# A change to a kernel

A Trainium2 kernel in Tile. Each change is traced through the code before it is run; then its result is given, and at the end why.

## The inputs

From the reference program:

~~~python
D_MODEL = 1024
BATCH = 1
SEQ = 256
DEPTH = 2
A_HEADS = 16
A_KV_HEADS = 4
A_HEAD_DIM = 64
A_REP = A_HEADS // A_KV_HEADS
IDX_HEADS = 8
IDX_DIM = 64
IDX_TOPK_MAX = 256
Q_BLOCK = 128
A_Q = A_HEADS * A_HEAD_DIM
A_KV = A_KV_HEADS * A_HEAD_DIM
A_IN = A_Q + 2 * A_KV + IDX_HEADS * IDX_DIM + IDX_DIM + IDX_HEADS
A_SPLITS = (A_Q, A_Q + A_KV, A_Q + 2 * A_KV, A_Q + 2 * A_KV + IDX_HEADS * IDX_DIM,
            A_Q + 2 * A_KV + IDX_HEADS * IDX_DIM + IDX_DIM)
B_HEADS = 4
B_DK = D_MODEL // 2 // B_HEADS
B_DV = D_MODEL // B_HEADS
B_GATE_RANK = 16
B_GATE_TAU = 16.0
B_CHUNK = 64
B_QK = B_HEADS * B_DK
B_V = B_HEADS * B_DV
B_IN = 2 * B_QK + 2 * B_V + B_GATE_RANK
B_SPLITS = (B_QK, 2 * B_QK, 2 * B_QK + B_V, 2 * B_QK + 2 * B_V)
D_FF = 4 * D_MODEL
ROPE_THETA = 500000.0
ROT_DIM = A_HEAD_DIM // 4
LN_EPS = 1e-5
RMS_EPS = 1e-6
DN_ALPHA = (2 * DEPTH) ** 0.25
DN_BETA = (8 * DEPTH) ** -0.25
N_A_LAYERS = (DEPTH + 1) // 2
N_B_LAYERS = DEPTH // 2
N_MIXERS = 2
def setup_inputs(seed=0):
    out = dict(first_inputs(seed))
    for name, value in second_inputs(seed + 1).items():
        if name != "x":
            out[name + "_2"] = value
    return out
def setup_inputs(seed=0):
    import zlib
    import numpy as np
    out = dict(_drawn_inputs(seed))
    spreads = {}
    factors = {'b_b_a': 7.078,
     'b_g_norm': 8.0,
     'mla_q_norm_2': 8.0,
     'mla_kv_norm_2': 8.0,
     'hgrn_lb_logits_2': 8.0,
     'hgrn_out_norm_2': 5.923}
    for name, (base, spread) in spreads.items():
        noise = np.random.default_rng([zlib.crc32(name.encode()), seed]).standard_normal(out[name].shape)
        drawn = base * np.exp(spread * noise) if base else spread * noise
        out[name] = __import__('jax').numpy.asarray(drawn.astype(out[name].dtype))
    for name, factor in factors.items():
        out[name] = (out[name] * factor).astype(out[name].dtype)
    return out
~~~

## The kernel

This version passes the check below.

~~~python
import math
from contextlib import ExitStack
import concourse.bass as bass
import concourse.tile as tile
from concourse import mybir
from concourse._compat import with_exitstack
from concourse.masks import make_identity
F32 = mybir.dt.float32
F32R = mybir.dt.float32r
I32 = mybir.dt.int32
AF = mybir.ActivationFunctionType
ALU = mybir.AluOpType
P = 128
L = 256
D = 1024
KD = D // P
NEG = -1.0e30
ALPHA = 4.0 ** 0.25
LN_EPS = 1e-5
RMS_EPS = 1e-6
HALVES = (0, 1)
N_RAW = 4
N_W = 16
N_ACT = 14
class Parts:
    def __init__(self, pieces, per, make=None):
        self.pieces, self.per, self.make = pieces, per, make
    def piece(self, k):
        while len(self.pieces) <= k // self.per:
            self.pieces.append(self.make())
        return self.pieces[k // self.per]
    def at(self, k, *idx):
        hi, lo = self.piece(k)
        k %= self.per
        return hi[(slice(None), k) + idx], lo[(slice(None), k) + idx]
    def span(self, k, n, cols):
        hi, lo = self.piece(k)
        k %= self.per
        return hi[:, k:k + n, cols], lo[:, k:k + n, cols]
    def heads(self, e):
        return Parts([tuple(x.rearrange("p k (h e) -> p k h e", e=e) for x in p) for p in self.pieces], self.per)
class Net:
    def __init__(self, ctx, tc, d):
        self.tc, self.nc, self.d = tc, tc.nc, d
        nc = self.nc
        sb = lambda name, bufs: ctx.enter_context(tc.tile_pool(name=name, bufs=bufs))
        self.cp = sb("consts", 1)
        self.raw = sb("raw", N_RAW)
        self.w = sb("w", N_W)
        self.slots = sb("slots", N_ACT)
        self.xtp = sb("xt", 8)
        self.s1 = sb("s1", 6)
        self.sm = sb("sm", 3)
        self.rp = sb("rope", 2)
        self.half = sb("half", 2)
        self.ps = ctx.enter_context(tc.tile_pool(name="ps", bufs=1, space=bass.MemoryType.PSUM))
        self.ident = self.cp.tile([P, P], F32, name="ident")
        make_identity(nc, self.ident)
        self.pending = []
        self.exponent = self.const("exponent", 4)
        nc.gpsimd.memset(self.exponent, -0.5)
    def psum(self, *shape):
        return self.ps.tile([P, *shape], F32, name="ps", tag="ps", bufs=4)
    def pa(self, *shape):
        return self.ps.tile([P, *shape], F32, name="pa", tag="pa", bufs=2)
    def pb(self, *shape):
        return self.ps.tile([P, *shape], F32, name="pb", tag="pb")
    def pc(self, *shape):
        return self.ps.tile([P, *shape], F32, name="pc", tag="pc")
    def a4(self, *shape, dt=F32):
        return self.slots.tile([P, *shape], dt, name="slot", tag="slot")
    def t1(self, *shape, dt=F32):
        return self.s1.tile([P, *shape], dt, name="t1", tag="t1")
    def small(self, tag, *shape, dt=F32):
        return self.sm.tile([P, *shape], dt, name=tag, tag=tag)
    def kb2(self, tag, *shape):
        return self.half.tile([P, *shape], F32, name=tag, tag=tag)
    def const(self, name, *shape, dt=F32):
        return self.cp.tile([P, *shape], dt, name=name)
    def row(self, ap, n=D):
        t = self.t1(n) if n <= L else self.a4(n)
        self.nc.sync.dma_start(t, ap.partition_broadcast(P))
        return t
    def split(self, hi, lo, src):
        self.nc.scalar.activation(hi, src, AF.Copy)
        self.nc.vector.tensor_sub(lo, src, hi.bitcast(F32))
    def loadk(self, ap, k0, k, c0, c):
        per = max(1, min(k, 1024 // c))
        pieces = []
        for o in range(k0, k0 + k, per):
            raw = self.raw.tile([P, per, c], F32, name="raw", tag="raw")
            self.nc.sync.dma_start(raw, ap[o * P:(o + per) * P, c0:c0 + c].rearrange("(k p) f -> p k f", p=P))
            hi, lo = (self.w.tile([P, per, c], F32R, name="w", tag="w") for _ in range(2))
            self.split(hi, lo, raw)
            pieces.append((hi, lo))
        return Parts(pieces, per)
    def new_xt(self):
        return Parts([], 4, lambda: [self.xtp.tile([P, 4, L], F32R, name="xt", tag="xt") for _ in range(2)])
    def mm3(self, out, s, m, start, stop):
        mm = self.nc.tensor.matmul
        mm(out, s[1], m[0], start=start, stop=False)
        mm(out, s[0], m[1], start=False, stop=False)
        mm(out, s[0], m[0], start=False, stop=stop)
    @staticmethod
    def at(parts, k, *idx):
        return parts.at(k, *idx)
    def later(self, fn):
        self.pending.append(fn)
    def flush(self):
        fns, self.pending = self.pending, []
        for fn in fns:
            fn()
    def turned(self, dst, src, t):
        n = src.shape[1] // P
        p = self.psum(n, P)
        for j in range(n):
            self.nc.tensor.transpose(p[:, j], src[:, j * P:j * P + P], self.ident)
        self.nc.scalar.copy(dst[:, :, t * P:t * P + P], p)
    def transposed(self, dst, k0, src, t, psum):
        n = src.shape[1] // P
        p = psum(n, P)
        for k in range(n):
            self.nc.tensor.transpose(p[:, k], src[:, k * P:(k + 1) * P], self.ident)
        dh, dl = dst.span(k0, n, slice(t * P, t * P + P))
        self.split(dh, dl, p)
    def rstd(self, var, n, eps, scale=1.0):
        p = self.nc.gpsimd
        x, y = self.small("rs_x", n), self.small("rs_y", n)
        p.tensor_scalar(x, var, scale, eps, op0=ALU.mult, op1=ALU.add)
        p.tensor_tensor(y, x, self.exponent[:, :n], ALU.pow)
        return y
    def post_norm(self, x, t, banks, g, b, xt):
        v = self.nc.vector
        s = self.a4(D)
        st = self.small("bn", 2, 6)
        for n in range(2):
            c = slice(n * 512, n * 512 + 512)
            v.scalar_tensor_tensor(s[:, c], x[:, c], ALPHA, banks[n], op0=ALU.mult, op1=ALU.add)
            v.bn_stats(st[:, n], s[:, c])
        mv = self.small("mv", 2)
        v.bn_aggr(mv, st)
        r = self.rstd(mv[:, 1:2], 1, LN_EPS)
        for n in range(2):
            c = slice(n * 512, n * 512 + 512)
            v.scalar_tensor_tensor(s[:, c], s[:, c], mv[:, 0:1], g[:, c], op0=ALU.subtract, op1=ALU.mult)
            v.scalar_tensor_tensor(s[:, c], s[:, c], r, b[:, c], op0=ALU.mult, op1=ALU.add)
            if xt is not None:
                self.transposed(xt, 4 * n, s[:, c], t, self.pa)
        return s
    def norm_rows(self, gname, bname, i):
        return self.row(self.d[gname][i:i + 1, :]), self.row(self.d[bname][i:i + 1, :])
    def proj_a(self, xt, w, t, width):
        o = self.psum(width)
        for k in range(KD):
            self.mm3(o, self.at(xt, k, slice(t * P, t * P + P)), self.at(w, k), k == 0, k == KD - 1)
        self.flush()
        return o
    def groups_a(self, xt, w_in, cols, use):
        ws = [self.loadk(w_in, 0, KD, c, 512) for c in cols]
        for t in HALVES:
            for i, w in enumerate(ws):
                use(i, t, self.proj_a(xt, w, t, 512))
    def out_proj(self, yt, w):
        banks = None
        for k0 in (0, 4):
            ws = [self.loadk(w, k, 2, 0, D) for k in (k0, k0 + 2)]
            if banks is None:
                banks = [[self.psum(512) for _ in range(2)] for _ in HALVES]
            for t in HALVES:
                for n in range(2):
                    for k in range(k0, k0 + 4):
                        self.mm3(banks[t][n], self.at(yt, k, slice(t * P, t * P + P)),
                                 self.at(ws[(k - k0) // 2], k % 2, slice(n * 512, n * 512 + 512)),
                                 k == 0, k == KD - 1)
            yield banks
    def out_proj_all(self, yt, w):
        ws = self.loadk(w, 0, KD, 0, D)
        banks = []
        for t in HALVES:
            o = [self.psum(512) for _ in range(2)]
            for n, k in [(n, k) for k in range(KD) for n in range(2)] if t == 0 else \
                    [(n, k) for n in range(2) for k in range(KD)]:
                self.mm3(o[n], self.at(yt, k, slice(t * P, t * P + P)),
                         self.at(ws, k, slice(n * 512, n * 512 + 512)), k == 0, k == KD - 1)
            banks.append(o)
        return banks
    def ffn(self, x, xt, w_up, w_down, act, cols, groups, norm, head, late=3, tail=None):
        hs, wd = {}, {}
        def load(gi):
            def make():
                hh = self.a4(2, 2, L, dt=F32R)
                return hh[:, 0], hh[:, 1]
            hs[gi] = Parts([], 2, make)
            return [self.loadk(w_up, 0, KD, c, 256) for c in cols(gi)]
        def up(gi, ws):
            banks = [self.psum(2, L) for _ in ws]
            for w, p in zip(ws, banks):
                for blk in range(2):
                    for k in range(KD):
                        self.mm3(p[:, blk], self.at(w, k, slice(blk * P, blk * P + P)), self.at(xt, k),
                                 k == 0, k == KD - 1)
            self.split(*hs[gi].span(0, 2, slice(0, L)), act(banks))
        def up_half(gi, ws, t):
            r = act([self.proj_a(xt, w, t, 256) for w in ws])
            self.later(lambda: self.transposed(hs[gi], 0, r, t, self.psum))
        def down(gi, t, ns=range(2)):
            if gi not in wd:
                wd[gi] = self.loadk(w_down, gi * 2, 2, 0, D)
            for n in ns:
                for blk in range(2):
                    self.mm3(acc[t][n], self.at(hs[gi], blk, slice(t * P, t * P + P)),
                             self.at(wd[gi], blk, slice(n * 512, n * 512 + 512)),
                             gi == 0 and blk == 0, gi == groups - 1 and blk == 1)
        ws = [load(gi) for gi in range(head)]
        for t in HALVES:
            for gi in range(head):
                up_half(gi, ws[gi], t)
        self.flush()
        acc = [[self.pa(512), self.pa(512)], [self.pb(512), self.pc(512)]]
        for gi in range(groups):
            if head <= gi + 1 < groups:
                up(gi + 1, load(gi + 1))
            if gi == 4 and tail is not None:
                tail()
            down(gi, 0)
            if gi < groups - late:
                down(gi, 1)
        new = self.new_xt()
        g, b = norm()
        out = [self.post_norm(x[0], 0, acc[0], g, b, new)]
        for n in range(2):
            for gi in range(groups - late, groups):
                down(gi, 1, (n,))
        out.append(self.post_norm(x[1], 1, acc[1], g, b, new))
        return out, new
    def relu2(self, banks):
        r = self.kb2("pr", *banks[0].shape[1:])
        self.nc.scalar.activation(r, banks[0], AF.Relu)
        self.nc.scalar.activation(r, r, AF.Square)
        return r
    def swiglu(self, banks):
        r = self.kb2("pr", *banks[0].shape[1:])
        self.nc.scalar.activation(r, banks[0], AF.Silu)
        self.nc.vector.tensor_mul(r, r, banks[1])
        return r
    def mix_norm(self, x, banks, norm):
        new = self.new_xt()
        g, b = norm
        out = [self.post_norm(x[t], t, banks[t], g, b, new) for t in HALVES]
        return out, new
    def masks(self):
        nc = self.nc
        self.causal = self.const("causal", L)
        nc.gpsimd.memset(self.causal, 0.0)
        nc.gpsimd.affine_select(self.causal[:, P:], self.causal[:, P:], pattern=[[-1, P]],
                                compare_op=ALU.is_ge, fill=NEG, base=0, channel_multiplier=1)
    def trig(self, tables):
        nc = self.nc
        v = nc.vector
        n = sum(dim // 2 for _, _, dim in tables)
        inv = self.t1(n)
        pi = self.const("pos_i", len(tables) * 2, dt=I32)
        pf = self.const("pos_f", len(tables) * 2)
        c = 0
        spans = []
        for i, (pos, theta, dim) in enumerate(tables):
            with nc.allow_non_contiguous_dma("256 positions"):
                nc.sync.dma_start(pi[:, 2 * i:2 * i + 2], pos.rearrange("o (t p) -> p (o t)", p=P))
            for j in range(dim // 2):
                nc.gpsimd.memset(inv[:, c + j:c + j + 1], float(theta ** (-2.0 * j / dim)))
            spans.append((c, dim // 2))
            c += dim // 2
        v.tensor_copy(pf, pi)
        ang = self.t1(2, n)
        for i, (o, h) in enumerate(spans):
            for t in HALVES:
                v.tensor_scalar_mul(ang[:, t, o:o + h], inv[:, o:o + h], pf[:, 2 * i + t:2 * i + t + 1])
        magic = 12582912.0
        k = self.t1(2, n)
        v.tensor_scalar(k, ang, 1.0 / (2.0 * math.pi), magic, op0=ALU.mult, op1=ALU.add)
        v.tensor_scalar_add(k, k, -magic)
        c1 = 6.28125
        c2 = 0.0019350051879882812
        c3 = 2.0 * math.pi - c1 - c2
        for cst in (c1, c2, c3):
            v.scalar_tensor_tensor(ang, k, -cst, ang, op0=ALU.mult, op1=ALU.add)
        top = 3.1415925
        quarter = self.t1(2, n)
        v.tensor_scalar_add(quarter, ang, 0.5 * math.pi)
        v.tensor_scalar(k, quarter, math.pi, 2.0 * math.pi, op0=ALU.is_gt, op1=ALU.mult)
        v.tensor_sub(quarter, quarter, k)
        for z in (ang, quarter):
            v.tensor_scalar(z, z, top, -top, op0=ALU.min, op1=ALU.max)
        out = [(self.const(f"cc{i}", 2, 2 * h), self.const(f"ss{i}", 2, 2 * h)) for i, (_, h) in enumerate(spans)]
        def sines():
            for (o, h), (cc, ss) in zip(spans, out):
                for dst, z, sc in ((cc[:, :, :h], quarter, 1.0), (cc[:, :, h:], quarter, 1.0),
                                   (ss[:, :, :h], ang, -1.0), (ss[:, :, h:], ang, 1.0)):
                    nc.scalar.activation(dst, z[:, :, o:o + h], AF.Sin, scale=sc)
        return out, sines
    def rope(self, x, table, t):
        v = self.nc.vector
        cc, ss = table[0][:, t:t + 1], table[1][:, t:t + 1]
        h, n = x.shape[1], x.shape[2]
        half = n // 2
        y = self.rp.tile([P, h, n], F32, name="rope", tag="rope")
        z = self.rp.tile([P, h, n], F32, name="rope", tag="rope")
        bc = lambda s: s.to_broadcast([P, h, s.shape[2]])
        v.tensor_mul(z[:, :, :half], x[:, :, half:], bc(ss[:, :, :half]))
        v.tensor_mul(z[:, :, half:], x[:, :, :half], bc(ss[:, :, half:]))
        v.tensor_mul(y, x, bc(cc))
        v.tensor_add(x, y, z)
    def attend(self, t, heads, dv, logits, bias, scale, v, ot, k0):
        nc = self.nc
        nk = (t + 1) * P
        per = len(heads)
        batch = min(512 // nk, per // 2)
        den = self.small("den", per)
        acc = self.pc(per, dv)
        order = list(range(0, per, 2)) + list(range(1, per, 2))
        for b0 in range(0, per, batch):
            hs = order[b0:b0 + batch]
            lg = self.pa(batch, nk)
            for i, h in enumerate(hs):
                logits(lg[:, i], heads[h])
            z = self.kb2("z", batch, nk)
            m = self.small("mx", batch)
            for i in range(batch):
                nc.vector.tensor_tensor_reduce(z[:, i], lg[:, i], bias, scale, -3.0e38, ALU.add, ALU.max,
                                               m[:, i:i + 1])
            nm = self.small("nmx", batch)
            nc.vector.tensor_scalar_mul(nm, m, -1.0)
            pt = self.pb(batch, t + 1, P)
            for i, h in enumerate(hs):
                nc.scalar.activation(z[:, i], z[:, i], AF.Exp, bias=nm[:, i:i + 1], accum_out=den[:, h:h + 1])
                for j in range(t + 1):
                    nc.tensor.transpose(pt[:, i, j], z[:, i, j * P:j * P + P], self.ident)
            pts = self.kb2("pt", batch, t + 1, P)
            nc.scalar.copy(pts, pt)
            for i, h in enumerate(hs):
                for j in range(t + 1):
                    nc.tensor.matmul(acc[:, h], pts[:, i, j], v(heads[h], j), start=j == 0, stop=j == t)
        r = self.small("rden", per)
        nc.vector.reciprocal(r, den)
        o = self.kb2("pt", per, dv)
        nc.vector.tensor_mul(o, acc, r.unsqueeze(2).to_broadcast([P, per, dv]))
        self.transposed(ot, k0, o.rearrange("p h d -> p (h d)"), t, self.pb)
    def top_mask(self, t, work, k, bias):
        v = self.nc.vector
        nk = work.shape[2]
        score, cur = work[:, 0], work[:, 0]
        for i in range(k // 8):
            m8 = self.small(f"m8_{t}", 8)
            v.max(m8, cur)
            if i < k // 8 - 1:
                nxt = work[:, 1 + i % 2]
                v.match_replace(nxt, m8, cur, -3.0e38)
                cur = nxt
        thr = m8[:, 7:8]
        eq, run, gt = (work[:, i] for i in (1, 2, 3))
        cnt = self.small(f"cnt_{t}", 1)
        v.tensor_scalar(gt, score, thr, 0.0, op0=ALU.is_gt, op1=ALU.add, accum_out=cnt)
        v.tensor_scalar(eq, score, thr, None, op0=ALU.is_equal)
        v.tensor_tensor_scan(run, eq, eq, cnt, ALU.bypass, ALU.add)
        v.scalar_tensor_tensor(run, run, float(k), eq, op0=ALU.is_le, op1=ALU.mult)
        v.tensor_add(run, run, gt)
        v.tensor_scalar(run, run, -NEG, NEG, op0=ALU.mult, op1=ALU.add)
        v.tensor_add(bias, run, self.causal[:, L - nk:])
    def dsa(self, xt, ci, table):
        nc, v = self.nc, self.nc.vector
        w_in = self.d["a_w_in"][0]
        heads, kvh, dh, ih = 16, 4, 64, 8
        c_iq, c_ik = heads * dh + 2 * kvh * dh, heads * dh + 2 * kvh * dh + ih * dh
        iq = self.a4(2, ih, dh)
        iqt = self.a4(4, L)
        ikw = self.t1(2, 2, dh)
        iw = self.small("iw", 2, ih)
        ikt = self.t1(L)
        def index_queries(t):
            o = self.proj_a(xt, ci, t, 512)
            nc.scalar.copy(iq[:, t], o.rearrange("p (h d) -> p h d", d=dh))
            self.rope(iq[:, t, :, :16], table, t)
            self.later(lambda: self.turned(iqt, iq[:, t].rearrange("p h d -> p (h d)"), t))
        def index_keys():
            n = dh + ih
            o = self.proj_b(xt, cs, 0, n)
            f = self.t1(L)
            nc.scalar.copy(f[:n], o[:n])
            def back():
                p = self.psum(2, n)
                for t in HALVES:
                    nc.tensor.transpose(p[:, t], f[:n, t * P:t * P + P], self.ident[:n, :n])
                for i in range(2):
                    nc.scalar.copy(ikw[:, :, i], p[:, :, :dh])
                nc.scalar.activation(iw, p[:, :, dh:], AF.Copy, scale=ih ** -0.5)
                for t in HALVES:
                    self.rope(ikw[:, t, :, :16], table, t)
                self.later(turn)
            def turn():
                p = self.psum(L)
                for t in HALVES:
                    nc.tensor.transpose(p[:, t * P:t * P + P], ikw[:, t].rearrange("p h d -> p (h d)"), self.ident)
                nc.scalar.copy(ikt, p)
            self.later(back)
        def scores(t):
            nk = (t + 1) * P
            work = self.a4(4, L)[:, :, :nk]
            sc = work[:, 0]
            batch = 512 // nk
            order = list(range(0, ih, 2)) + list(range(1, ih, 2))
            for b0 in range(0, ih, batch):
                hs = order[b0:b0 + batch]
                p = self.pa(batch, nk)
                for i, h in enumerate(hs):
                    r = slice((h % 2) * dh, (h % 2) * dh + dh)
                    nc.tensor.matmul(p[:, i], iqt[r, h // 2, t * P:t * P + P], ikt[r, :nk], start=True, stop=True)
                rl = self.kb2("z", batch, nk)
                nc.scalar.activation(rl, p, AF.Relu, scale=dh ** -0.5)
                for i, h in enumerate(hs):
                    v.scalar_tensor_tensor(sc, rl[:, i], iw[:, t, h:h + 1], sc if h else self.causal[:, L - nk:],
                                           op0=ALU.mult, op1=ALU.add)
            return work
        def keys_values(t):
            o = self.proj_a(xt, ckv, t, 512).rearrange("p (h d) -> p h d", d=dh)
            kd = self.kb2("pr", kvh, 2, dh)
            for i in range(2):
                nc.scalar.copy(kd[:, :, i], o[:, :kvh])
            nc.scalar.copy(val[:, t], o[:, kvh:])
            kd = kd.rearrange("p h two d -> p (h two) d")
            self.rope(kd[:, :, :16], table, t)
            self.later(lambda: self.turned(ktt, kd.rearrange("p h d -> p (h d)"), t))
        def queries(g):
            cq = self.loadk(w_in, 0, KD, g * 512, 512)
            qt = self.a4(4, L)
            def half(t):
                o = self.proj_a(xt, cq, t, 512)
                q = self.kb2("pr", 8, dh)
                nc.scalar.copy(q, o.rearrange("p (h d) -> p h d", d=dh))
                self.rope(q[:, :, :16], table, t)
                self.later(lambda: self.turned(qt, q.rearrange("p h d -> p (h d)"), t))
            for t in HALVES:
                half(t)
            return qt
        def attention(g, qt):
            for t in HALVES:
                nk = (t + 1) * P
                def logits(out, h):
                    r = slice((h % 2) * dh, (h % 2) * dh + dh)
                    nc.tensor.matmul(out, qt[r, h % 8 // 2, t * P:t * P + P], ktt[r, h // 4, :nk],
                                     start=True, stop=True)
                self.attend(t, range(8 * g, 8 * g + 8), dh, logits, bias[t], dh ** -0.5,
                            lambda h, j: val[:, j, h // 4], ot, 4 * g)
        cs = self.loadk(w_in, 0, KD, c_ik, dh + ih)
        index_queries(0)
        index_keys()
        index_queries(1)
        ckv = self.loadk(w_in, 0, KD, heads * dh, 512)
        val = self.a4(2, kvh, dh)
        ktt = self.a4(kvh, L)
        keys_values(0)
        works = [scores(t) for t in HALVES]
        keys_values(1)
        ot = self.new_xt()
        q0 = queries(0)
        self.flush()
        bias = [self.const(f"bias{t}", (t + 1) * P) for t in HALVES]
        for t in HALVES:
            self.top_mask(t, works[t], min(256, L // 4), bias[t])
        attention(0, q0)
        q1 = queries(1)
        self.flush()
        attention(1, q1)
        *_, banks = self.out_proj(ot, self.d["a_w_o"][0])
        return banks
    def level_masks(self):
        nc = self.nc
        self.levels = []
        s = 1
        while s < P:
            m = self.const(f"level{s}", P // 2)
            nc.gpsimd.memset(m, 1.0)
            nb = P // (2 * s)
            v = m.rearrange("p (b s) -> p b s", s=s)
            nc.gpsimd.affine_select(v, v, pattern=[[-2 * s, nb], [0, s]], compare_op=ALU.is_ge, fill=0.0,
                                    base=0, channel_multiplier=1)
            nc.gpsimd.affine_select(v, v, pattern=[[2 * s, nb], [0, s]], compare_op=ALU.is_ge, fill=0.0,
                                    base=s - 1, channel_multiplier=-1)
            self.levels.append((s, m))
            s *= 2
    def recur(self, q, k, a, heads):
        nc, v = self.nc, self.nc.vector
        acc = self.a4(2, heads, P)
        for t in HALVES:
            p = self.pa(heads, P)
            for h in range(heads):
                c = slice(t * P, t * P + P)
                nc.tensor.matmul(p[:, h], k[:, h, c], q[:, h, c], start=True, stop=True)
            v.tensor_mul(acc[:, t], p, self.ident.unsqueeze(1).to_broadcast([P, heads, P]))
        v.tensor_mul(q, q, a)
        flat = lambda x: x.rearrange("p h l -> p (h l)")
        for s, mask in self.levels:
            nb = P // (2 * s)
            ps = []
            for t in HALVES:
                p = self.pa(heads, P // 2)
                for h in range(heads):
                    right = q[:, h, t * P:t * P + P].rearrange("p (b two s) -> p b two s", two=2, s=s)[:, :, 1]
                    nc.tensor.matmul(p[:, h], k[:, h, t * P:t * P + P], right, start=True, stop=True)
                ps.append(p)
            pair = lambda x: flat(x).rearrange("p (b two s) -> p b two s", two=2, s=s)
            n = heads * L // (2 * s)
            pa, pq, pk = pair(a), pair(q), pair(k)
            v.tensor_mul(pq[:, :, 1], pq[:, :, 1], pa[:, :, 0, s - 1:s].to_broadcast([P, n, s]))
            v.tensor_mul(pk[:, :, 0], pk[:, :, 0], pa[:, :, 1, s - 1:s].to_broadcast([P, n, s]))
            v.tensor_mul(pa[:, :, 1, s - 1], pa[:, :, 1, s - 1], pa[:, :, 0, s - 1])
            m = mask.bitcast(I32).unsqueeze(1).to_broadcast([P, heads, P // 2])
            for t in HALVES:
                dst = acc[:, t].rearrange("p h (b two s) -> p h b two s", two=2, s=s)[:, :, :, 1]
                v.copy_predicated(dst, m.rearrange("p h (b s) -> p h b s", s=s),
                                  ps[t].rearrange("p h (b s) -> p h b s", s=s))
        return acc
    def recur_out(self, q, k, acc, heads, dv, val):
        nc = self.nc
        per = 512 // dv
        kn = self.a4(heads, P)
        p = self.pc(heads, P)
        for h in range(heads):
            nc.tensor.transpose(p[:, h], k[:, h, :P], self.ident)
        nc.scalar.copy(kn, p)
        st = self.a4(heads, dv)
        for t in HALVES:
            for h0 in range(0, heads, per):
                o = self.pb(per, dv)
                for i in range(per):
                    h = h0 + i
                    nc.tensor.matmul(o[:, i], acc[:, t, h], val(t, h), start=True, stop=t == 0)
                    if t:
                        nc.tensor.matmul(o[:, i], q[:, h, P:], st[:, h], start=False, stop=True)
                if t == 0:
                    p = self.pc(per, dv)
                    for i in range(per):
                        nc.tensor.matmul(p[:, i], kn[:, h0 + i], val(0, h0 + i), start=True, stop=True)
                    nc.scalar.copy(st[:, h0:h0 + per], p)
                yield t, h0, o
    def gated_norm(self, o, heads, dv, gate):
        nc, v = self.nc, self.nc.vector
        ss = self.small("ss", heads)
        for h in range(heads):
            j = self.t1(L)
            nc.scalar.activation(j[:, :dv], o[:, h], AF.Square, accum_out=ss[:, h:h + 1])
        r = self.rstd(ss, heads, RMS_EPS, 1.0 / dv)
        for h in range(heads):
            v.scalar_tensor_tensor(gate[:, h], o[:, h], r[:, h:h + 1], gate[:, h], op0=ALU.mult, op1=ALU.mult)
    def proj_b(self, xt, w, c, n=P):
        o = self.psum(L)
        for k in range(KD):
            self.mm3(o[:n], self.at(w, k, slice(c, c + n)), self.at(xt, k), k == 0, k == KD - 1)
        self.flush()
        return o
    def proj_b2(self, xt, w):
        o = self.psum(2, L)
        for j in range(2):
            for k in range(KD):
                self.mm3(o[:, j], self.at(w, k, slice(j * P, j * P + P)), self.at(xt, k), k == 0, k == KD - 1)
        self.flush()
        return o
    def gla(self, xt):
        nc, v, d = self.nc, self.nc.vector, self.d
        w_in = d["b_w_in"][0]
        heads, dk, dv, rank = 4, 128, 256, 16
        qk = heads * dk
        g_norm = self.row(d["b_g_norm"][0:1, :], dv)
        val = [self.a4(heads, dv) for _ in HALVES]
        def use_v(i, t, o):
            nc.scalar.copy(val[t][:, 2 * i:2 * i + 2], o.rearrange("p (h d) -> p h d", d=dv))
        self.groups_a(xt, w_in, (2 * qk, 2 * qk + 512), use_v)
        wg = self.loadk(w_in, 0, KD, 2 * qk + 2 * heads * dv, rank)
        o = self.proj_b(xt, wg, 0, rank)
        low = self.t1(L)
        nc.scalar.copy(low[:rank], o[:rank])
        a = self.a4(heads, L)
        e = self.a4(heads, L)
        for h in range(heads):
            z = self.psum(L)
            nc.tensor.matmul(z, self.w_a2[:rank, h * dk:h * dk + dk], low[:rank], start=True, stop=True)
            b = self.cols[:, h:h + 1]
            nc.scalar.activation(e[:, h], z, AF.Abs, bias=b)
            v.tensor_scalar(a[:, h], z, b, 0.0, op0=ALU.add, op1=ALU.min)
        nc.scalar.activation(e, e, AF.Exp, scale=-1.0)
        nc.scalar.activation(e, e, AF.Ln, bias=1.0)
        v.tensor_sub(a, a, e)
        nc.scalar.activation(a, a, AF.Exp, scale=1.0 / 16.0)
        q = self.a4(heads, L)
        k = self.a4(heads, L)
        for dst, c0, sc in ((q, 0, dk ** -0.5), (k, qk, 1.0)):
            for i in range(2):
                w = self.loadk(w_in, 0, KD, c0 + i * 256, 256)
                o = self.proj_b2(xt, w)
                nc.scalar.activation(dst[:, 2 * i:2 * i + 2], o, AF.Copy, scale=sc)
        acc = self.recur(q, k, a, heads)
        gate = [self.a4(heads, dv) for _ in HALVES]
        def use_r(i, t, o):
            gt = gate[t][:, 2 * i:2 * i + 2]
            nc.scalar.activation(gt, o.rearrange("p (h d) -> p h d", d=dv), AF.Silu)
            v.tensor_mul(gt, gt, g_norm.unsqueeze(1).to_broadcast([P, 2, dv]))
        def gates(i):
            self.groups_a(xt, w_in, (2 * qk + heads * dv + 512 * i,), lambda _, t, o: use_r(i, t, o))
        yt = self.new_xt()
        gates(0)
        for i, (t, h0, o) in enumerate(self.recur_out(q, k, acc, heads, dv, lambda t, h: val[t][:, h])):
            y = gate[t][:, h0:h0 + 2]
            if i == 1:
                gates(1)
            self.gated_norm(o, 2, dv, y)
            self.transposed(yt, 2 * h0, y.rearrange("p h d -> p (h d)"), t, self.pc)
        return self.out_proj_all(yt, d["b_w_o"][0])
    def setup_small(self):
        nc, v, d = self.nc, self.nc.vector, self.d
        r = self.t1(P)
        nc.sync.dma_start(r[:4], d["b_b_a"][0].rearrange("(h p) -> h p", p=P))
        nc.sync.dma_start(r[4:20], d["hgrn_lb_logits_2"].rearrange("i (h p) -> (i h) p", p=P))
        p = self.psum(20)
        nc.tensor.transpose(p, r[:20], self.ident[:20, :20])
        self.cols = self.const("cols", 20)
        v.tensor_copy(self.cols, p)
        self.w_a2 = self.const("w_a2", 512)
        nc.sync.dma_start(self.w_a2[:16], d["b_w_a2"][0])
        l0, l1 = self.cols[:, 4:12], self.cols[:, 12:20]
        m = self.small("lb_m", 8)
        v.tensor_max(m, l0, l1)
        e = self.small("lb_e", 2, 8)
        v.tensor_sub(e[:, 0], l0, m)
        v.tensor_sub(e[:, 1], l1, m)
        nc.scalar.activation(e, e, AF.Exp)
        v.tensor_add(m, e[:, 0], e[:, 1])
        v.reciprocal(m, m)
        for i in range(2):
            v.tensor_mul(e[:, i], e[:, i], m)
        self.lb = self.const("lb", 8)
        v.tensor_add(self.lb, e[:, 0], e[:, 1])
        v.tensor_sub(self.lb, self.lb, e[:, 0])
        self.lb1 = self.const("lb1", 8)
        v.tensor_scalar(self.lb1, self.lb, -1.0, 1.0, op0=ALU.mult, op1=ALU.add)
    def hgrn(self, xt):
        nc, v, d = self.nc, self.nc.vector, self.d
        w_in = d["hgrn_w_in_2"][0]
        heads, dk = 4, 128
        norm = self.row(d["hgrn_out_norm_2"][0:1, :])
        def keys(g):
            a, k = self.a4(heads, L), self.a4(heads, L)
            for i in range(2):
                hs = slice(2 * i, 2 * i + 2)
                o = self.proj_b2(xt, self.loadk(w_in, 0, KD, D + g * 512 + i * 256, 256))
                nc.scalar.activation(a[:, hs], o, AF.Sigmoid)
                nc.scalar.activation(k[:, hs], o, AF.Sigmoid, scale=-1.0)
                for h in (2 * i, 2 * i + 1):
                    c = slice(4 * g + h, 4 * g + h + 1)
                    v.tensor_scalar(a[:, h], a[:, h], self.lb1[:, c], self.lb[:, c], op0=ALU.mult, op1=ALU.add)
                    v.tensor_scalar_mul(k[:, h], k[:, h], self.lb1[:, c])
            q = self.a4(heads, L)
            for i in range(2):
                hs = slice(2 * i, 2 * i + 2)
                o = self.proj_b2(xt, self.loadk(w_in, 0, KD, g * 512 + i * 256, 256))
                nc.scalar.activation(q[:, hs], o, AF.Sigmoid)
                v.tensor_mul(q[:, hs], q[:, hs], o)
            return q, k, a
        def values(g):
            val, gate = self.a4(2, heads, dk), self.a4(2, heads, dk)
            n = norm[:, g * 512:g * 512 + 512].rearrange("p (h d) -> p h d", d=dk)
            def use(i, t, o):
                o = o.rearrange("p (h d) -> p h d", d=dk)
                if i == 0:
                    nc.scalar.copy(val[:, t], o)
                else:
                    nc.scalar.activation(gate[:, t], o, AF.Sigmoid)
                    v.tensor_mul(gate[:, t], gate[:, t], o)
                    v.tensor_mul(gate[:, t], gate[:, t], n)
            self.groups_a(xt, w_in, (2 * D + g * 512, 3 * D + g * 512), use)
            return val, gate
        yt = self.new_xt()
        def finish(g, q, k, acc, val, gate):
            for t, _, o in self.recur_out(q, k, acc, heads, dk, lambda t, h: val[:, t, h]):
                self.gated_norm(o, heads, dk, gate[:, t])
                self.transposed(yt, 4 * g, gate[:, t].rearrange("p h d -> p (h d)"), t, self.pc)
        v0 = values(0)
        q0, k0, a0 = keys(0)
        acc0 = self.recur(q0, k0, a0, heads)
        q1, k1, a1 = keys(1)
        finish(0, q0, k0, acc0, *v0)
        acc1 = self.recur(q1, k1, a1, heads)
        v1 = values(1)
        finish(1, q1, k1, acc1, *v1)
        *_, banks = self.out_proj(yt, d["hgrn_w_o_2"][0])
        return banks
    def mla(self, xt, table):
        nc, v, d = self.nc, self.nc.vector, self.d
        heads, nope, rope, dv, r = 8, 128, 64, 128, 256
        w_d = d["mla_w_dqkv_2"][0]
        wc = self.loadk(w_d, 0, KD, 0, 512)
        wr = self.loadk(w_d, 0, KD, 512, rope)
        norms = [self.row(d[n][0:1, :], r) for n in ("mla_q_norm_2", "mla_kv_norm_2")]
        ct = Parts([(self.a4(4, L, dt=F32R), self.a4(4, L, dt=F32R))], 4)
        krt = self.t1(L)
        def latents(t):
            o = self.proj_a(xt, wc, t, 512)
            c = self.kb2("pr", 2, r)
            ss = self.small("ss", 2)
            for i in range(2):
                nc.scalar.activation(c[:, i], o[:, i * r:i * r + r], AF.Square, accum_out=ss[:, i:i + 1])
            rs = self.rstd(ss, 2, RMS_EPS, 1.0 / r)
            for i in range(2):
                v.scalar_tensor_tensor(c[:, i], o[:, i * r:i * r + r], rs[:, i:i + 1], norms[i],
                                       op0=ALU.mult, op1=ALU.mult)
            self.later(lambda: self.transposed(ct, 0, c.rearrange("p i r -> p (i r)"), t, self.psum))
        def rope_key():
            o = self.proj_b(xt, wr, 0, rope)
            f = self.t1(L)
            nc.scalar.copy(f[:rope], o[:rope])
            kr = self.t1(2, 2, rope)
            def back():
                p = self.psum(2, rope)
                for t in HALVES:
                    nc.tensor.transpose(p[:, t], f[:rope, t * P:t * P + P], self.ident[:rope, :rope])
                for i in range(2):
                    nc.scalar.copy(kr[:, :, i], p)
                for t in HALVES:
                    self.rope(kr[:, t], table, t)
                self.later(turn)
            def turn():
                p = self.psum(L)
                for t in HALVES:
                    nc.tensor.transpose(p[:, t * P:t * P + P], kr[:, t].rearrange("p i d -> p (i d)"), self.ident)
                nc.scalar.copy(krt, p)
            self.later(back)
        def two(s, m, c):
            for k in range(2):
                self.mm3(c, s(k), m(k), k == 0, k == 1)
        def heads4(g):
            qrt = self.a4(2, L)
            wq = self.loadk(d["mla_w_uq_2"][0], 0, 2, g * 768, 768).heads(nope + rope)
            wkv = self.loadk(d["mla_w_ukv_2"][0], 0, 2, g * 1024, 1024).heads(nope + dv)
            val = self.a4(2, 4, dv)
            def half(t):
                ts = slice(t * P, t * P + P)
                o = self.psum(4, rope)
                two(lambda k: self.at(ct, k, ts), lambda k: self.at(wq, k, slice(None), slice(nope, None)), o)
                q = self.t1(4, rope)
                nc.scalar.copy(q, o)
                self.rope(q, table, t)
                o = self.psum(4, dv)
                two(lambda k: self.at(ct, 2 + k, ts), lambda k: self.at(wkv, k, slice(None), slice(nope, None)), o)
                nc.scalar.copy(val[:, t], o)
                self.flush()
                self.later(lambda: self.turned(qrt, q.rearrange("p h e -> p (h e)"), t))
            for t in HALVES:
                half(t)
            out = []
            for ww, c0 in ((wq, 0), (wkv, 2)):
                dst = self.a4(4, L)
                out.append(dst)
                for h in range(0, 4, 2):
                    o = self.psum(2, L)
                    for i in range(2):
                        two(lambda k: self.at(ww, k, h + i, slice(0, nope)), lambda k: self.at(ct, c0 + k), o[:, i])
                    nc.scalar.copy(dst[:, h:h + 2], o)
                    self.flush()
            return *out, qrt, val
        def attention(g, qn, kn, qrt, val):
            for t in HALVES:
                nk = (t + 1) * P
                def logits(out, h):
                    rr = slice((h % 2) * rope, (h % 2) * rope + rope)
                    ts = slice(t * P, t * P + P)
                    nc.tensor.matmul(out, qn[:, h, ts], kn[:, h, :nk], start=True, stop=False)
                    nc.tensor.matmul(out, qrt[rr, h // 2, ts], krt[rr, :nk], start=False, stop=True)
                self.attend(t, range(4), dv, logits, self.causal[:, L - nk:], (nope + rope) ** -0.5,
                            lambda h, j: val[:, j, h], ot, 4 * g)
        for t in HALVES:
            latents(t)
        rope_key()
        ot = self.new_xt()
        h0 = heads4(0)
        attention(0, *h0)
        h1 = heads4(1)
        attention(1, *h1)
        *_, banks = self.out_proj(ot, d["mla_w_o_2"][0])
        return banks
    def ple_proj(self, i):
        nc, d = self.nc, self.d
        wp = self.loadk(d["ple_w_proj_2"][i], 0, 2, 0, D)
        pp = self.a4(2, 2, L, dt=F32R)
        pt = Parts([(pp[:, 0], pp[:, 1])], 2)
        pe = []
        for t in HALVES:
            p = self.t1(L)
            nc.sync.dma_start(p, d["p_2"][i, 0, t * P:t * P + P])
            self.transposed(pt, 0, p, t, self.psum)
        for t in HALVES:
            e = self.a4(2, 512)
            for n in range(2):
                o = self.psum(512)
                for k in range(2):
                    self.mm3(o, self.at(pt, k, slice(t * P, t * P + P)),
                             self.at(wp, k, slice(n * 512, n * 512 + 512)), k == 0, k == 1)
                nc.scalar.copy(e[:, n], o)
            pe.append(e)
        return pe
    def ple(self, x, xt, i, pe, last):
        nc, v, d = self.nc, self.nc.vector, self.d
        banks = self.out_proj_all(xt, d["ple_w_gate_2"][i])
        new = None if last else self.new_xt()
        out = []
        for t in HALVES:
            s = self.a4(D)
            width = 256 if last else 512
            for c0 in range(0, D, width):
                n, c, b = c0 // 512, slice(c0, c0 + width), slice(c0 % 512, c0 % 512 + width)
                g = self.kb2("pr", width)
                nc.scalar.activation(g, banks[t][n][:, b], AF.Sigmoid)
                v.tensor_mul(g, g, pe[t][:, n, b])
                v.tensor_add(s[:, c], x[t][:, c], g)
                if last:
                    nc.sync.dma_start(self.out[0, t * P:t * P + P, c], s[:, c])
                else:
                    self.transposed(new, 4 * n, s[:, c], t, self.pa)
            out.append(s)
        return out, new
_INS = [
    "x", "positions", "a_w_in", "a_w_o", "b_w_in", "b_w_a2", "b_b_a", "b_g_norm", "b_w_o", "ln_mix_g", "ln_mix_b",
    "mlp_w_up", "mlp_w_down", "ln_mlp_g", "ln_mlp_b", "p_2", "positions_2", "mla_w_dqkv_2", "mla_q_norm_2",
    "mla_kv_norm_2", "mla_w_uq_2", "mla_w_ukv_2", "mla_w_o_2", "hgrn_w_in_2", "hgrn_lb_logits_2",
    "hgrn_out_norm_2", "hgrn_w_o_2", "ffn_w_in_2", "ffn_w_down_2", "ln_mix_g_2", "ln_mix_b_2", "ln_ffn_g_2",
    "ln_ffn_b_2", "ple_w_proj_2", "ple_w_gate_2",
]
_OUTS = [((1, L, D), "float32")]
@with_exitstack
def kernel_body(ctx: ExitStack, tc: tile.TileContext, d: dict, out: bass.AP):
    net = Net(ctx, tc, d)
    nc = net.nc
    net.out = out
    net.masks()
    x = []
    xt = net.new_xt()
    (rot_a, rot_b), sines = net.trig([(d["positions"], 500000.0, 16), (d["positions_2"], 10000.0, 64)])
    def load_x(t):
        s = net.a4(D)
        for n in range(2):
            c = slice(n * 512, n * 512 + 512)
            nc.sync.dma_start(s[:, c], d["x"][0, t * P:t * P + P, c])
        x.append(s)
    def turn_x(t):
        for n in range(2):
            net.transposed(xt, 4 * n, x[t][:, n * 512:n * 512 + 512], t, net.psum)
    load_x(0)
    with tc.manual_schedule(engines={mybir.EngineType.Activation, mybir.EngineType.DVE}):
        turn_x(0)
        ci = net.loadk(d["a_w_in"][0], 0, KD, D + 512, 512)
    net.later(lambda: turn_x(1))
    net.later(sines)
    load_x(1)
    banks = net.dsa(xt, ci, rot_a)
    x, xt = net.mix_norm(x, banks, net.norm_rows("ln_mix_g", "ln_mix_b", 0))
    net.level_masks()
    net.setup_small()
    f2 = d["ffn_w_down_2"].shape[1]
    pe = []
    def mlp(i):
        return net.ffn(x, xt, d["mlp_w_up"][i], d["mlp_w_down"][i], net.relu2, lambda g: [g * 256], 16,
                       lambda: net.norm_rows("ln_mlp_g", "ln_mlp_b", i), head=3)
    def glu(i):
        return net.ffn(x, xt, d["ffn_w_in_2"][i], d["ffn_w_down_2"][i], net.swiglu,
                       lambda g: [g * 256, f2 + g * 256], f2 // 256,
                       lambda: net.norm_rows("ln_ffn_g_2", "ln_ffn_b_2", i), head=2,
                       tail=lambda: pe.append(net.ple_proj(i)))
    x, xt = mlp(0)
    banks = net.gla(xt)
    x, xt = net.mix_norm(x, banks, net.norm_rows("ln_mix_g", "ln_mix_b", 1))
    x, xt = mlp(1)
    banks = net.mla(xt, rot_b)
    x, xt = net.mix_norm(x, banks, net.norm_rows("ln_mix_g_2", "ln_mix_b_2", 0))
    x, xt = glu(0)
    x, xt = net.ple(x, xt, 0, pe[0], False)
    banks = net.hgrn(xt)
    x, xt = net.mix_norm(x, banks, net.norm_rows("ln_mix_g_2", "ln_mix_b_2", 1))
    x, xt = glu(1)
    net.ple(x, xt, 1, pe[1], True)
def kernel(**inputs):
    import numpy as _np
    import concourse.bacc as _bacc
    import concourse.tile as _tile
    from concourse import mybir as _mybir
    from concourse.bass_utils import run_bass_kernel_spmd as _run
    nc = _bacc.Bacc("TRN2", target_bir_lowering=False, num_devices=1)
    arrays, d = {}, {}
    for name in _INS:
        a = _np.ascontiguousarray(inputs[name])
        arrays[f"in_{name}_dram"] = a
        d[name] = nc.dram_tensor(f"in_{name}_dram", a.shape, _mybir.dt.from_np(a.dtype), kind="ExternalInput").ap()
    shape, dtype = _OUTS[0]
    dt = _mybir.dt.from_np(_np.dtype(dtype))
    out = nc.dram_tensor("out_0_dram", shape, dt, kind="ExternalOutput").ap()
    with _tile.TileContext(nc) as tc:
        kernel_body(tc, d, out)
    r = _run(nc, [arrays], core_ids=[0])
    return r.results[0]["out_0_dram"]
~~~

## The check

Each version is built for the chip and then run in the instruction-level simulator with its race detector on. The run must end, and the outputs must be finite and agree with the reference within bounds. A version can fail by a data race, a semaphore race, a deadlock, NaN or inf, wrong values, a read of memory that it has not written, or a refusal by the build. The simulator fills memory that was never written with NaN and refuses most reads of bytes that still belong to an earlier tile. Tile gives a tile its slot at its first write; tiles of one tag take their slots in the order in which the code first writes them, while other ready work may be reordered; a deadlock over slots is found when the kernel is built. The race detector takes semaphore waits and drains, with what follows from them, as order. Queue order serves between TensorE's matmuls and transposes, except in the row-tile case below; on another engine it does not order a compute instruction's write after an earlier compute instruction's read, whatever the distance. It also counts as data races, when nothing orders them, two engines on one PSUM bank and 32-partition quadrant, reads included; two matmuls from different row tiles of one tiling mode into one bank and quadrant; and two Pool instructions in which different Q7 cores both read or both write the same 16 partitions, the cores being counted from each operand's start partition. A wait on an engine's compute instruction covers its earlier compute instructions. Most reads of SBUF or PSUM bytes last written under another tensor's name are refused, padding included.

## Change 1, to the kernel above

~~~diff
--- before.py
+++ after.py
@@ -870,7 +870,7 @@
     def glu(i):
         return net.ffn(x, xt, d["ffn_w_in_2"][i], d["ffn_w_down_2"][i], net.swiglu,
                        lambda g: [g * 256, f2 + g * 256], f2 // 256,
-                       lambda: net.norm_rows("ln_ffn_g_2", "ln_ffn_b_2", i), head=2,
+                       lambda: net.norm_rows("ln_ffn_g_2", "ln_ffn_b_2", i), head=3,
                        tail=lambda: pe.append(net.ple_proj(i)))
     x, xt = mlp(0)
     banks = net.gla(xt)
~~~

### Trace

1. The diff has one hunk, in `glu(i)`: `head=2` becomes `head=3` in the call to `net.ffn` with `net.swiglu`. It touches tag `w` (`N_W = 16`), tag `raw` (4), PSUM tag `ps` (4 banks), tag `slot` (14) through `hs`, tag `pr` (2), and the loop test `if head <= gi + 1 < groups`. Both `glu(0)` and `glu(1)` use it. `mlp` is unchanged and already uses 3.

2. Size of one load. `load(gi)` calls `self.loadk(w_up, 0, KD, c, 256)` for each column in `cols(gi)`. In `loadk`, `per = max(1, min(8, 1024 // 256)) = 4`, so the loop over `o` makes two pieces, each with a hi and a lo tile of tag `w`. That is 4 tiles per call. `mlp` has one column per group, so its three groups take 12 of 16 slots. `glu` has two columns, `[g * 256, f2 + g * 256]`, so each group takes 8.

3. The head loads are `ws = [load(gi) for gi in range(head)]`. Before the change: 2 x 8 = 16 tiles, exactly the pool. After it: w1..w8 for group 0, w9..w16 for group 1, w17..w24 for group 2, which is 24 tiles over 16 slots. Question: can w17 obtain a slot before it is needed?

4. Readers. The loop is `for t in HALVES: for gi in range(head): up_half(gi, ws[gi], t)`. The order is (0,t0), (1,t0), (2,t0), (0,t1), (1,t1), (2,t1). Each `up_half` runs `self.proj_a(xt, w, t, 256)` for both weights, and `proj_a` reads all eight k blocks, hence both pieces, hi and lo. So every one of w1..w16 has readers at t1, in (0,t1) or (1,t1). None of the 16 slots can be released until some of those matmuls have run. Earlier weights left in the pool only take slots away, since w1..w16 already need all of them.

5. Could the scheduler bring (0,t1) ahead of (2,t0)? Its inputs, `xt` and w1..w8, are ready, so data dependences alone permit it. Its output, however, is `o = self.psum(width)`, a tile of tag `ps`. Tiles of one tag are first written in code order. The two `ps` tiles of (2,t0) are created before those of (0,t1), apart from transposes flushed between them, which also use `ps`. The first write of the first (2,t0) bank is `mm(out, s[1], m[0], start=start, stop=False)` with `m[0]` the hi piece of group 2, namely w17. Thus (0,t1) cannot start its bank until that matmul has been placed.

6. The cycle follows. w17's first write, the `activation(hi, src, AF.Copy)` in `split`, needs a `w` slot. The slot needs a t1 matmul of group 0 or 1 to have run. That matmul needs its `ps` tile, whose first write comes after the `ps` tile of (2,t0). The (2,t0) tile's first write reads w17. Four PSUM banks do not help, because the tag's order of first writes is what blocks, not a shortage of banks. Group 1's t1 matmuls lie later still, so they offer no way out.

7. `raw` has 4 slots: each raw tile is released after its `split`. The raw for w17/w18 can be loaded, but its split stalls, which joins the same stall and adds no independent cause.

8. Remaining places. `hs` takes one more `slot` tile at the head: `self.a4(2, 2, L, dt=F32R)` is 4 KiB per partition inside an existing pool, so space does not grow. `pr` holds two tiles: the previous `r` is consumed by the flush inside the next `proj_a`, before the tile after it is needed. The main loop starts at `up(3, load(3))` for gi = 2, so groups 0 to 2 are each produced once and no index is missed. The value of `f2` is not printed; if there are at least three groups the indices are good.

9. Weighing. No new operand form or byte range appears, so values and races give nothing to rank. The slot cycle in tag `w` against tag `ps` is certain on every schedule, arises in `glu(0)`, and is found when the kernel is built. The forecast is a deadlock.

Verdict before the run: it deadlocks (chance of passing: 3 in 100).

### Result

The version deadlocked.

~~~text
DeadlockException: Deadlock detected!
Tile w_6933 (needed by I-6935, InstActivation from kernel.py::85) is waiting for a slot of tag 'w' (without tag= or offset=, a tile's tag is its name) of pool 'w' (bufs=16); all of that tag's slots are held by w_6885, w_6886, w_6891, w_6892, w_6897, w_6898, w_6903, w_6904, w_6909, w_6910, w_6915, w_6916, w_6921, w_6922, w_6927, w_6928.
Tile raw_7310 (needed by I-7311, InstDMACopy from kernel.py::92) is waiting for a slot of tag 'raw' (without tag= or offset=, a tile's tag is its name) of pool 'raw' (bufs=4); all of that tag's slots are held by raw_6931, raw_6937, raw_6943, raw_6949.
If the tiles on a line above must be live at the same time, raise bufs= for their tag or give some of them another tag.
  line 902, in kernel: with _tile.TileContext(nc) as tc:
~~~

## Trying a fix

Steps 3 to 6 found this fault. `w_6933`, wanted by the `split` activation I-6935, is w17; the sixteen named holders, `w_6885` to `w_6928`, are w1 to w16. `raw_7310` only queues behind the four raws still waiting for a split, as step 7 said.

~~~diff
--- before.py
+++ after.py
@@ -212,8 +212,8 @@
                              self.at(wd[gi], blk, slice(n * 512, n * 512 + 512)),
                              gi == 0 and blk == 0, gi == groups - 1 and blk == 1)
-        ws = [load(gi) for gi in range(head)]
-        for t in HALVES:
-            for gi in range(head):
-                up_half(gi, ws[gi], t)
+        for gi in range(head):
+            ws = load(gi)
+            for t in HALVES:
+                up_half(gi, ws, t)
         self.flush()
         acc = [[self.pa(512), self.pa(512)], [self.pb(512), self.pc(512)]]
~~~

Group 0's t1 matmuls now precede group 2's load and `ps` tiles in code, so w1 to w8 can release for w17 to w24; two groups fill the 16 slots exactly. `head=3` stays and no pool grows. The order also changes in `mlp`, yet each `hs` half, flush and `pr` tile keeps its pattern. A second fault hidden later in the kernel is the remaining risk, and a small one. Chance of passing: 92 in 100.

The patched version passed the check.

The run confirms that with `head=3` kept, ordering the head by group frees the slots in time; the patched version was not run on a chip. The patch cures the fault. It gives up the order in which every group's t0 half came before any t1 half, in `mlp` too, where 12 tiles already fitted. A larger `N_W` is another place, at 4 KiB per partition a slot; no run tested whether it fits.

## Why change 1 failed

The rule that decides is the one the check states: tiles of one tag are first written in code order, and a deadlock over slots is found when the kernel is built. A weight slot returns only after its last reader, and that reader waits its turn in tag `ps`. Before the change, `head=2` protected these lines in `glu` by loading exactly as many tiles as tag `w` has slots.

On a chip. The build stops while the instructions are being ordered, so no program exists and nothing reaches a chip.

The trace in hindsight. The forecast was right, and by the real cause. Steps 2 to 6 are the deciding ones and hold. The patched version passed with the same 24 head tiles and the same 16 slots, only in another order, so the order of readers decided and not the total alone. Step 7's reading of the `raw` stall as a consequence is borne out too, since tag `raw` still has 4 slots. Step 8 left `f2` open; the pass supports its view that the indices are good. No second fault showed.

To carry over. When a change raises how many weight groups are loaded ahead, multiply the groups by the tiles each caller loads per group (columns, pieces, `hi` and `lo`) and compare with the tag's slots. If it exceeds them, check whether the readers that free a slot can run before the first reader of the extra tiles, given the order of first writes in their PSUM tag; if they cannot, put the freeing readers earlier in the code, load fewer groups ahead, or give the tag more slots where the memory allows it.
